# A change to a kernel

A Trainium2 kernel in raw Bass. Each change is traced through the code before it is run; then its result is given, and at the end why.

## The inputs

From the reference program:

~~~python
D_MODEL = 1024
BATCH = 1
SEQ = 1024
DEPTH = 1
DEC_BATCH = 1
DEC_SEQ = 512
PAST_LEN = 128
D_FF = 2816
N_HEADS_A = 8
N_KV_A = 2
HEAD_DIM_A = 64
GROUP_A = N_HEADS_A // N_KV_A
WINDOW = 128
BLOCK = 128
N_HEADS_B = 8
Q_LORA = 256
KV_LORA = 128
NOPE_B = 64
ROPE_B = 32
QK_DIM_B = NOPE_B + ROPE_B
V_DIM_B = 64
ROPE_THETA = 10000.0
EPS = 1e-6
A_Q = N_HEADS_A * HEAD_DIM_A
A_KV = N_KV_A * HEAD_DIM_A
IN_WIDTH = A_Q + 2 * A_KV + Q_LORA + KV_LORA + ROPE_B
MIX_WIDTH = N_HEADS_A * HEAD_DIM_A + N_HEADS_B * V_DIM_B
N_MOD = 9
kernel_name = "hymba_swa_mla_macaron_adaln_encoder"
_drawn_inputs = setup_inputs
def setup_inputs(seed: int = 0) -> dict:
    key = jax.random.key(seed)
    ks = jax.random.split(key, 32)
    f32 = jnp.float32
    def nrm(k, shape, std):
        return jax.random.normal(k, shape, f32) * std
    def gain(k, dim):
        return 1.0 + 0.02 * jax.random.normal(k, (DEPTH, dim), f32)
    L = DEPTH
    return {
        "x_prompt": nrm(ks[0], (BATCH, SEQ, D_MODEL), 1.0),
        "x_sample": nrm(ks[1], (DEC_BATCH, DEC_SEQ, D_MODEL), 1.0),
        "c_prompt": nrm(ks[2], (BATCH, D_MODEL), 1.0),
        "c_sample": nrm(ks[3], (DEC_BATCH, D_MODEL), 1.0),
        "ada_w": nrm(ks[4], (L, D_MODEL, N_MOD * D_MODEL), D_MODEL ** -0.5),
        "ada_b": nrm(ks[5], (L, N_MOD * D_MODEL), 0.02),
        "ffn1_norm": gain(ks[6], D_MODEL),
        "ffn1_wg": nrm(ks[7], (L, D_MODEL, D_FF), D_MODEL ** -0.5),
        "ffn1_wu": nrm(ks[8], (L, D_MODEL, D_FF), D_MODEL ** -0.5),
        "ffn1_wd": nrm(ks[9], (L, D_FF, D_MODEL), D_FF ** -0.5),
        "mix_norm": gain(ks[10], D_MODEL),
        "w_in": nrm(ks[11], (L, D_MODEL, IN_WIDTH), D_MODEL ** -0.5),
        "swa_q_norm": gain(ks[12], HEAD_DIM_A),
        "swa_k_norm": gain(ks[13], HEAD_DIM_A),
        "swa_sink": nrm(ks[14], (L, N_HEADS_A), 0.5),
        "mla_q_lora_norm": gain(ks[15], Q_LORA),
        "mla_w_uq": nrm(ks[16], (L, Q_LORA, N_HEADS_B * QK_DIM_B), Q_LORA ** -0.5),
        "mla_kv_lora_norm": gain(ks[17], KV_LORA),
        "mla_w_ukv": nrm(ks[18], (L, KV_LORA, N_HEADS_B * (NOPE_B + V_DIM_B)), KV_LORA ** -0.5),
        "mla_q_norm": gain(ks[19], QK_DIM_B),
        "mla_k_norm": gain(ks[20], QK_DIM_B),
        "w_out": nrm(ks[21], (L, MIX_WIDTH, D_MODEL), MIX_WIDTH ** -0.5),
        "ffn2_norm": gain(ks[22], D_MODEL),
        "ffn2_wg": nrm(ks[23], (L, D_MODEL, D_FF), D_MODEL ** -0.5),
        "ffn2_wu": nrm(ks[24], (L, D_MODEL, D_FF), D_MODEL ** -0.5),
        "ffn2_wd": nrm(ks[25], (L, D_FF, D_MODEL), D_FF ** -0.5),
        "final_norm": gain(ks[26], D_MODEL),
    }
def setup_inputs(seed=0):
    import zlib
    import numpy as np
    out = dict(_drawn_inputs(seed))
    spreads = {}
    factors = {'ffn1_norm': 6.682,
     'mix_norm': 8.0,
     'swa_q_norm': 8.0,
     'swa_k_norm': 8.0,
     'swa_sink': 8.0,
     'mla_q_lora_norm': 8.0,
     'mla_kv_lora_norm': 8.0,
     'mla_q_norm': 8.0,
     'mla_k_norm': 8.0,
     'ffn2_norm': 7.522,
     'final_norm': 2.823}
    for name, (base, spread) in spreads.items():
        noise = np.random.default_rng([zlib.crc32(name.encode()), seed]).standard_normal(out[name].shape)
        drawn = base * np.exp(spread * noise) if base else spread * noise
        out[name] = __import__('jax').numpy.asarray(drawn.astype(out[name].dtype))
    for name, factor in factors.items():
        out[name] = (out[name] * factor).astype(out[name].dtype)
    return out
~~~

## The kernel

This version passes the check below. Parts that the changes do not touch are left out, as marked.

~~~python
from contextlib import ExitStack
import concourse.bass as bass
import numpy as np
from concourse import mybir
F32 = mybir.dt.float32
F32R = mybir.dt.float32r
BF16 = mybir.dt.bfloat16
ALU = mybir.AluOpType
ACT = mybir.ActivationFunctionType
AX_X = mybir.AxisListType.X
P = 128
D = 1024
KD = D // P
S_PROMPT, S_SAMPLE = 1024, 512
TOK = S_PROMPT + S_SAMPLE
CH = 512
NCH = TOK // CH
NT = TOK // P
TPC = CH // P
F = 2816
FT = F // P
N_MOD = 9
NJ = N_MOD * KD
# ... lines 24 to 26 left out
QKB = NOPE + ROPE
QL, KVL = 256, 128
W_IN = HA * DA + 2 * KVA * DA + QL + KVL + ROPE
SH1, SC1, G1, SH2, SC2, G2, SH3, SC3, G3 = range(N_MOD)
ROW_G = NJ
ROW_QL = ROW_G + 3 * KD
ROW_KVL = ROW_QL + QL // P
ROW_QN = ROW_KVL + 1
ROW_KN = ROW_QN + 1
# ... lines 36 to 41 stand in the diff
            return ctx.enter_context(nc.semaphore(name))
        def sb(scope, name, shape, dt=F32):
            return scope.enter_context(nc.sbuf_tensor(name, shape, dt))
        PS = ctx.enter_context(nc.psum_tensor("PS", [P, 8, 512], F32))
        ident = sb(ctx, "ident", [P, P])
        ones = sb(ctx, "ones", [P, P])
# ... lines 48 to 79 stand in the diff
        x_out = sb(s4, "x_out", [P, 2, KD, P])
        y_sb = sb(s4, "y_sb", [P, 2, D])
        y_sq = sb(s4, "y_sq", [P, D])
        fgain = sb(s4, "fgain", [P, D])
        s4.close()
        sW.close()
        sA = ExitStack()
        q_ring = sb(sA, "q_ring", [P, QR, 2, CH], F32R)
        k_hi = sb(sA, "k_hi", [P, 2 * S_PROMPT], F32R)
        k_lo = sb(sA, "k_lo", [P, 2 * S_PROMPT], F32R)
        vv = sb(sA, "vv", [P, 2, S_PROMPT // P, 2, VB + 2])
# ... lines 91 to 161 left out
        row_plan = [(io["ada_b"].rearrange("a (r m) -> (a r) m", m=P), 0, NJ, P),
                    (io["ffn1_norm"].rearrange("a (r m) -> (a r) m", m=P), ROW_G, KD, P),
                    (io["mix_norm"].rearrange("a (r m) -> (a r) m", m=P), ROW_G + KD, KD, P),
                    (io["ffn2_norm"].rearrange("a (r m) -> (a r) m", m=P), ROW_G + 2 * KD, KD, P),
                    (io["mla_q_lora_norm"].rearrange("a (r m) -> (a r) m", m=P), ROW_QL, QL // P, P),
                    (io["mla_kv_lora_norm"], ROW_KVL, 1, P),
                    (io["mla_q_norm"][:, 0:NOPE], ROW_QN, 1, NOPE),
                    (io["mla_k_norm"][:, 0:NOPE], ROW_KN, 1, NOPE),
                    (io["c_prompt"].rearrange("a (r m) -> (a r) m", m=P), ROW_C, KD, P),
                    (io["c_sample"].rearrange("a (r m) -> (a r) m", m=P), ROW_C + KD, KD, P)]
        rows_landed = sem("rows_landed")
        consts_landed = sem("consts_landed")
        consts_set = sem("consts_set")
# ... lines 175 to 186 stand in the diff
        sq_used = sem("sq_used")
        root_ready = sem("root_ready")
        rstd_ready = sem("rstd_ready")
        xn_ready = sem("xn_ready")
        hi_ready = sem("hi_ready")
        h_ready = sem("h_ready")
        raw_landed = [sem(f"raw_landed{i}") for i in range(2)]
# ... lines 194 to 196 left out
        silu_done = sem("silu_done")
        prod_done = sem("prod_done")
        hid_hi_done = sem("hid_hi_done")
        hid_ready = sem("hid_ready")
        acc_done = sem("acc_done")
# ... lines 202 to 214 left out
        def start_counts(eng, owner):
            for s in Steps.made:
                if s.owner == owner:
                    eng.sem_inc(s.sem, 4 * len(s.steps))
# ... lines 219 to 262 left out
        block = ctx.enter_context(nc.Block())
        RS, WS, DS = 2, 3, 2
        NPAIR = FT // 2
        UNITS = 6
        PER_FFN = NPAIR * UNITS
        STEPS = NCH * 4 + NCH * KD
        def gu_step(f, it, n, c):
            return it * STEPS + (f * NPAIR * STEPS + STEPS + n * NCH + c + 1)
        def down_step(f, it, i):
# ... lines 272 to 282 stand in the diff
                        src = (wg, wu)[n % 2][:, :, bass.ds((it * 2 + n // 2) * P, P)]
                        dst = raw[:, n % RS, :].rearrange("p (k m) -> p k m", k=KD)
                    else:
# ... lines 286 to 326 stand in the diff
                        for t in range(2):
                            w = slice(m * P, (m + 1) * P)
                            col = slice(c * CH, (c + 1) * CH)
# ... lines 330 to 482 stand in the diff
                dve.memset(eps_col[:, i:i + 1], EPS * n)
# ... lines 484 to 510 stand in the diff
            for i in range(N_MW):
                if i >= RS:
                    sp.wait_ge(mw_ready, i - RS + 1)
                src, n = mix_pieces[i][0], mix_pieces[i][1]
                sp.dma_start(raw[:, i % RS, 0:n], src).then_inc(mw_landed[i % RS], 16)
        def mix_weight_hi(act):
            act.wait_ge(ffn_steps, gu_step(0, NPAIR - 1, 3, NCH - 1))
            for i in range(N_MW):
                _, n, hi, lo = mix_pieces[i]
                act.wait_ge(mw_landed[i % RS], 16 * (i // RS + 1))
                act.activation(hi, raw[:, i % RS, 0:n], ACT.Copy).then_inc(mw_hi_ready, 1)
        def mix_weight_lo(pool):
            for i in range(N_MW):
                _, n, hi, lo = mix_pieces[i]
                pool.wait_ge(mw_hi_ready, i + 1)
                pool.tensor_tensor(lo, raw[:, i % RS, 0:n], hi.bitcast(F32), ALU.subtract).then_inc(mw_ready, 1)
# ... lines 527 to 540 left out
        def pe_latent(pe, u):
            pe.wait_ge(vZ.sem, vZ.at(u, "ckv"))
            pe.wait_ge(aN.sem, aN.at(min(u + 1, NT - 1) if isinstance(u, int) else u + 1, "root"))
# ... lines 544 to 583 left out
        def act_n1(act, u):
            act.wait_ge(gN.sem, gN.at(u - 1, "h_lo"))
            act.activation(xs[:, :, :], XT[:, :, tok(u)], ACT.Square).then_inc(*aN.tick("square"))
# ... lines 587 to 591 left out
        def act_n3(act, u):
            act.wait_ge(vN.sem, vN.at(u, "h"))
            act.wait_ge(pZ.sem, pZ.at(u - 1, "z"))
            act.activation(ht_hi[:, :, :], hn[:, :, :], ACT.Copy).then_inc(*aN.tick("h_hi"))
# ... lines 596 to 604 left out
        def act_z2(act, u):
# ... lines 606 to 620 left out
            act.activation(krr[:, bass.ds(u, 1), :], kr_r[:, :].unsqueeze(1), ACT.Copy).then_inc(*aZ.tick("kr_kept"))
# ... lines 622 to 628 left out
        def act_m(act, u):
# ... lines 630 to 634 left out
            act.activation(s2_, PS[:, 6:8, 0:384], ACT.Square).then_inc(*aM.tick("q_copied"))
# ... lines 636 to 638 left out
            act.activation(vb_sb[:, :, 0:VB], kv[:, :, NOPE:NOPE + VB], ACT.Copy).then_inc(*aM.tick("v_copied"))
            act.wait_ge(vM.sem, vM.at(u, "q_sum"))
            act.activation(m_sq[:, :, 0:NOPE], kv[:, :, 0:NOPE], ACT.Square).then_inc(*aM.tick("k_square"))
            act.activation(st[:, 16:24], st[:, 16:24], ACT.Sqrt, bias=eps_col[:, 2:3]).then_inc(*aM.tick("q_root"))
# ... lines 643 to 645 left out
        def act_t(act, u):
            act.wait_ge(pT_.sem, pT_.at(u, "qT"))
            act.wait_ge(mq_written, (u - 1) * 32 + 64)
            act.activation(qT_st[:, 0, :, :].rearrange("p (b h) t -> p b (h t)", b=2), PS[0:QKB, 4:6, :], ACT.Copy,
                           scale=par[0:QKB, ROW_QN:ROW_QN + 1]).then_inc(*aT.tick("qT"))
            act.wait_ge(pT_.sem, pT_.at(u, "kT"))
            act.wait_ge(mk_written, (u - 1) * 32 + 64)
            act.activation(kT_st[:, 0, :, :].rearrange("p (b h) t -> p b (h t)", b=2), PS[0:QKB, 6:8, :], ACT.Copy,
                           scale=par[0:QKB, ROW_KN:ROW_KN + 1]).then_inc(*aT.tick("kT"))
# ... lines 655 to 662 left out
            dve.wait_ge(vN.sem, vN.at(u, "rstd"))
# ... lines 664 to 870 left out
        for first, n in seqs:
# ... lines 872 to 876 left out
        for seq, (first, n) in enumerate(seqs):
# ... lines 878 to 1036 left out
        def act_turn(act, un):
            if un.u in turn_no:
                act.wait_ge(o_turned, turn_no[un.u] + 1)
                dst, src = o_place(H_hi, un)
# ... lines 1041 to 1106 left out
        def dve_turn(dve, un):
            if un.u in turn_no:
                dve.wait_ge(o_hi_done, turn_no[un.u] + 1)
                dst, src = o_place(H_lo, un)
# ... lines 1111 to 1149 left out
        def attention_loads(sp):
# ... lines 1151 to 1178 left out
            def load_k(seq, head):
                first, n = seqs[seq]
# ... lines 1181 to 1190 left out
            def load_v(seq, pair):
                first, n = seqs[seq]
# ... lines 1193 to 1228 left out
        def wo_split_hi(act):
            act.wait_ge(o_turned, len(turns_out))
            with act.Fori(0, KD // 2) as it:
                for n in range(2):
                    act.wait_ge(wo_landed[n], it * 16 + 16)
                    act.wait_ge(wo_done, it * 6 + (3 * n + 3))
                    act.activation(W_hi[:, n, :], raw[:, n, :], ACT.Copy).then_inc(wo_hi, 1)
        def wo_split_lo(pool):
            pool.sem_inc(wo_ready, 2)
# ... lines 1238 to 1242 left out
        def wo_pe(pe):
            pe.wait_ge(o_lo_done, len(turns_out))
            with pe.Fori(0, KD // 2) as it:
                for n in range(2):
                    pe.wait_ge(wo_ready, it * 2 + (n + 3))
                    for c in range(NCH):
                        pe.wait_ge(wo_added, it * 6 + (3 * n + c + 1))
                        for k in range(KD):
                            w, col = slice(k * P, (k + 1) * P), slice(c * CH, (c + 1) * CH)
# ... lines 1252 to 1254 left out
        def wo_dve(dve):
            with dve.Fori(0, KD // 2) as it:
                for n in range(2):
                    for c in range(NCH):
                        dve.wait_ge(wo_done, it * 6 + (3 * n + c + 1 + 6))
                        xt = XT[:, bass.ds(it * 2 + n, 1), c * CH:(c + 1) * CH]
                        dve.scalar_tensor_tensor(out=xt, in0=PS[:, 3 * n + c, :].unsqueeze(1),
                                                 scalar=hgate[:, 1, bass.ds(it * 2 + n, 1), c:c + 1], in1=xt,
                                                 op0=ALU.mult, op1=ALU.add).then_inc(wo_added, 1)
        def last_pe(pe):
            pe.sem_inc(y_turned, 2)
# ... lines 1266 to 1282 left out
        def last_dve(dve):
            dve.sem_inc(y_scaled, 2)
            dve.wait_ge(fgain_landed, 16)
            with dve.Fori(0, NT // 2) as it:
                for n in range(2):
                    dve.wait_ge(y_turned, it * 2 + (n + 1))
                    dve.tensor_copy(x_out[:, n, :, :], XT[:, :, bass.ds((it * 2 + n) * P, P)]).then_inc(x_staged, 1)
                for n in range(2):
                    dve.wait_ge(y_root, it * 2 + (n + 1))
                    dve.reciprocal(y_st[:, n, 1:2], y_st[:, n, 1:2]).then_inc(y_rstd, 1)
# ... lines 1293 to 1297 left out
        def last_dma(sp):
            sp.wait_ge(acc_done, DS + 2 * NPAIR * NCH * KD)
            sp.dma_start(fgain[:, :], io["final_norm"][0, :].partition_broadcast(P)).then_inc(fgain_landed, 16)
            sp.sem_inc(y_written[0], 16)
            sp.sem_inc(y_written[1], 16)
            for y, first, tiles in ((io["y_prompt"], 0, S_PROMPT // P), (io["y_sample"], S_PROMPT // P, S_SAMPLE // P)):
                with sp.Fori(0, tiles // 2) as it:
                    for n in range(2):
                        sp.wait_ge(y_scaled, it * 2 + (first + n + 3))
                        sp.dma_start(y[0, bass.ds((it * 2 + n) * P, P), :], y_sb[:, n, :]).then_inc(y_written[n], 16)
            for n in range(2):
                sp.wait_ge(y_written[n], 16 + 16 * NT // 2)
        @block.sync
        def _(sp):
            sp.sem_inc(va_written, 16)
            sp.sem_inc(sw_written, 16)
            sp.sem_inc(vb_written, 16)
            sp.sem_inc(mq_written, 32)
            sp.sem_inc(mk_written, 32)
# ... lines 1317 to 1321 left out
            wo_loads(sp)
            sp.wait_ge(wo_ready, KD + 2)
            ffn_loads(sp, 1)
            last_dma(sp)
        @block.tensor
        def _(pe):
# ... lines 1328 to 1334 stand in the diff
            wo_pe(pe)
            norm_pe(pe, 1)
            ffn_pe(pe, 1)
            last_pe(pe)
        @block.scalar
# ... lines 1340 to 1346 stand in the diff
            attention_act(act)
            wo_split_hi(act)
            act.wait_ge(wo_done, 6 + KD * NCH)
            act.wait_ge(wo_added, 6 + KD * NCH)
            norm_act(act, 1)
            ffn_act(act, 1)
            last_act(act)
        @block.vector
        def _(dve):
# ... lines 1356 to 1363 stand in the diff
            norm_dve(dve, 1)
            ffn_dve(dve, 1)
            last_dve(dve)
        @block.gpsimd
        def _(pool):
            start_counts(pool, "pool")
            pool.sem_inc(w_ready, RS)
# ... lines 1371 to 1394 left out
def kernel(**inputs):
# ... lines 1396 to 1398 left out
    arrays, io = {}, {}
    def given(name, a):
        arrays[f"in_{name}"] = a
        io[name] = nc.dram_tensor(f"in_{name}", a.shape, mybir.dt.from_np(a.dtype), kind="ExternalInput").ap()
# ... lines 1403 to 1406 left out
    for name, s in (("y_prompt", S_PROMPT), ("y_sample", S_SAMPLE)):
        io[name] = nc.dram_tensor(f"out_{name}", (1, s, D), F32, kind="ExternalOutput").ap()
# ... lines 1409 to 1411 left out
~~~

## The check

Each version is built for the chip and then run in the instruction-level simulator with its race detector on. The run must end, and the outputs must be finite and agree with the reference within bounds. A version can fail by a data race, a semaphore race, a deadlock, NaN or inf, wrong values, a read of memory that it has not written, or a refusal by the build. The simulator fills memory that was never written with NaN and refuses most reads of bytes that still belong to an earlier tile.

## Change 1, to the kernel above

~~~diff
--- before.py
+++ after.py
@@ -36,6 +36,11 @@
 ROW_C = ROW_KN + 1
 NROW = ROW_C + 2 * KD
 QR, PR, MR = 4, 3, 5
+AR = 3
+ADA_FIRST = 3 * KD
+ADA_ITS = 8
+ADA_PER = (NJ - ADA_FIRST) // ADA_ITS
+ADA_AT = (1, 2, 3, 7, 8, 9)
 def build(nc, io):
     with ExitStack() as ctx:
         def sem(name):
@@ -48,32 +53,39 @@
         eps_col = sb(ctx, "eps_col", [P, 3])
         par = sb(ctx, "par", [P, NROW])
         mod = sb(ctx, "mod", [P, NJ, NCH])
-        hscale = sb(ctx, "hscale", [P, 3, KD, NCH])
-        hgate = sb(ctx, "hgate", [P, 3, KD, NCH])
+        by_block = mod[:, :, :].rearrange("p (b r k) c -> p b r k c", b=3, r=3)
+        hscale, hgate = by_block[:, :, 1, :, :], by_block[:, :, 2, :, :]
         y_st = sb(ctx, "y_st", [P, 2, 2])
+        silu_c = sb(ctx, "silu_c", [P, KD, 2])
         XT = sb(ctx, "XT", [P, KD, TOK])
         s0 = ExitStack()
-        ADA_SLOTS = 6
-        ada_w_sb = sb(s0, "ada_w_sb", [P, ADA_SLOTS, KD, CH])
+        ada_w_sb = sb(s0, "ada_w_sb", [P, 2, KD, NCH, CH])
         s0.close()
         sH = ExitStack()
         H_hi = sb(sH, "H_hi", [P, KD, TOK], F32R)
         H_lo = sb(sH, "H_lo", [P, KD, TOK], F32R)
+        s1 = ExitStack()
+        XR = 4
+        x_in = sb(s1, "x_in", [P, XR, D])
+        s1.close()
         sW = ExitStack()
         W_hi = sb(sW, "W_hi", [P, 3, KD * P], F32R)
         W_lo = sb(sW, "W_lo", [P, 3, KD * P], F32R)
         raw = sb(sW, "raw", [P, 2, KD * P])
-        tmp = sb(sW, "tmp", [P, 2, CH])
+        ada_r = sb(sW, "ada_r", [P, AR, 2, P])
+        ada_acc = sb(sW, "ada_acc", [P, 2, 2, P])
         s2 = ExitStack()
         rows = sb(s2, "rows", [P, P])
-        silu_c = sb(s2, "silu_c", [P, 2, KD])
-        x_in = sb(s2, "x_in", [P, 2, D])
+        ada_row = sb(s2, "ada_row", [2, 2, CH])
         x_sq = sb(s2, "x_sq", [P, 2, CH])
-        rstd = sb(s2, "rstd", [P, CH])
+        rstd = sb(s2, "rstd", [P, NCH, CH])
         xn = sb(s2, "xn", [P, 2, CH])
         s2.close()
         s3 = ExitStack()
         hid_hi = sb(s3, "hid_hi", [P, 2, TOK], F32R)
+        s3t = ExitStack()
+        hid_g = sb(s3t, "hid_g", [P, 2, TOK])
+        s3t.close()
         hid_lo = sb(s3, "hid_lo", [P, 2, TOK], F32R)
         s3.close()
         s4 = ExitStack()
@@ -175,12 +187,16 @@
         par_psum = sem("par_psum")
         par_ready = sem("par_ready")
         silu_ready = sem("silu_ready")
-        x_landed = [sem(f"x_landed{i}") for i in range(2)]
+        x_landed = [sem(f"x_landed{i}") for i in range(XR)]
         x_turned = sem("x_turned")
         x_kept_v = sem("x_kept_v")
         x_kept_s = sem("x_kept_s")
-        ada_landed = [sem(f"ada_landed{i}") for i in range(ADA_SLOTS)]
-        ada_used = sem("ada_used")
+        ada_landed = [sem(f"ada_landed{i}") for i in range(6)]
+        ada_used, ada_kept, ada_turned = sem("ada_used"), sem("ada_kept"), sem("ada_turned")
+        ada_r_landed = [sem(f"ada_r_landed{i}") for i in range(AR)]
+        ada_chain = sem("ada_chain")
+        ada_red, ada_mod_kept = sem("ada_red"), sem("ada_mod_kept")
+        gate_ready = sem("gate_ready")
         mod_copied = sem("mod_copied")
         mod_ready = sem("mod_ready")
         sq_ready = sem("sq_ready")
@@ -272,11 +288,29 @@
             return it * STEPS + (f * NPAIR * STEPS + STEPS + 4 * NCH + i + 1)
         def pair_start(f, it):
             return it * STEPS + (f * NPAIR * STEPS + STEPS)
+        def ffn_rounds(eng, f, body):
+            if f == 1:
+                with eng.Fori(0, NPAIR) as it:
+                    body(it, False)
+                return
+            body(0, False)
+            with eng.Fori(1, 1 + ADA_ITS) as it:
+                body(it, True)
+            with eng.Fori(1 + ADA_ITS, NPAIR) as it:
+                body(it, False)
+        def ada_unit(it, r):
+            return it * ADA_PER + (r - ADA_PER)
+        def ada_load(sp, it, r):
+            for q in range(KD // 2):
+                i = r * (KD // 2) + q
+                sp.wait_ge(ada_chain, ada_unit(it, r) * KD + (2 * q - 2 * AR + 2 + 2 * AR))
+                src = ada_src[:, 2 * q:2 * q + 2, bass.ds((ada_unit(it, r) + ADA_FIRST) * P, P)]
+                sp.dma_start(ada_r[:, i % AR, :, :], src).then_inc(ada_r_landed[i % AR], 16)
         def ffn_loads(sp, f):
             wg, wu, wd = (io[f"ffn{f + 1}_{w}"][0] for w in ("wg", "wu", "wd"))
             wg = wg.rearrange("(k p) f -> p k f", p=P)
             wu = wu.rearrange("(k p) f -> p k f", p=P)
-            with sp.Fori(0, NPAIR) as it:
+            def body(it, ada):
                 for n in range(UNITS):
                     sp.wait_ge(w_ready, it * UNITS + (f * PER_FFN + n + 1))
                     if n < 4:
@@ -286,41 +320,77 @@
                         src = wd[bass.ds((it * 2 + n - 4) * P, P), :]
                         dst = raw[:, n % RS, :]
                     sp.dma_start(dst, src).then_inc(raw_landed[n % RS], 16)
+                    if n == 1 and f == 0 and isinstance(it, int):
+                        for b in range(4, 6):
+                            ada_block_load(sp, b)
+                    for r in ((), (), (0,), (), (1, 2), (3, 4, 5))[n] if ada else ():
+                        ada_load(sp, it, r)
+            ffn_rounds(sp, f, body)
         def ffn_split_hi(act, f, it, n):
             act.wait_ge(raw_landed[n % RS], (it * (UNITS // RS) + (f * PER_FFN + n - n % RS) // RS + 1) * 16)
             act.wait_ge(ffn_steps, pair_start(f, it - 1) + 4 * NCH if n == 0 else
                         pair_start(f, it) + (0, 0, 0, NCH, 2 * NCH, 3 * NCH)[n])
             act.activation(W_hi[:, n % WS, :], raw[:, n % RS, :], ACT.Copy).then_inc(w_hi_ready, 1)
+        def ada_sum(dve, it, r):
+            a = r % 2
+            dve.wait_ge(ada_red, ada_unit(it, r) + 1)
+            for k in range(KD):
+                i = r * (KD // 2) + k // 2
+                if k % 2 == 0:
+                    dve.wait_ge(ada_r_landed[i % AR], it * (ADA_PER * (KD // 2) // AR * 16) +
+                                 (i // AR + 1 - ADA_PER * (KD // 2) // AR) * 16)
+                if k > 0:
+                    dve.wait_ge(ada_chain, ada_unit(it, r) * KD + (k + 2 * AR))
+                for s in range(2):
+                    acc_, w, c = ada_acc[:, a, s, :], ada_r[:, i % AR, k % 2, :], silu_c[:, k, s:s + 1]
+                    if k == 0:
+                        mm = dve.tensor_scalar(acc_, w, c, None, ALU.mult)
+                    else:
+                        mm = dve.scalar_tensor_tensor(out=acc_, in0=w, scalar=c, in1=acc_, op0=ALU.mult, op1=ALU.add)
+                mm.then_inc(ada_chain, 1)
         def ffn_split_lo(pool, f):
             base = f * PER_FFN
-            with pool.Fori(0, NPAIR) as it:
+            def body(it, ada):
                 for n in range(UNITS):
                     pool.wait_ge(w_hi_ready, it * UNITS + (base + n + 1))
                     pool.tensor_tensor(W_lo[:, n % WS, :], raw[:, n % RS, :], W_hi[:, n % WS, :].bitcast(F32),
                                        ALU.subtract).then_inc(w_ready, 1)
+            ffn_rounds(pool, f, body)
         def three_pass(pe, out, w_hi, w_lo, m_hi, m_lo, first, last):
             pe.matmul(out, w_hi, m_hi, start=first, stop=False)
             pe.matmul(out, w_hi, m_lo, start=False, stop=False)
             return pe.matmul(out, w_lo, m_hi, start=False, stop=last)
+        def ada_reduce(pe, it, r):
+            if r == 0:
+                pe.wait_ge(acc_done, it * (NCH * KD) + DS)
+            pe.wait_ge(ada_chain, ada_unit(it, r) * KD + (KD + 2 * AR))
+            for s in range(2):
+                mm = pe.matmul(PS[:, 6, 2 * r + s:2 * r + s + 1], ada_acc[:, r % 2, s, :], ones[:, 0:1],
+                               start=True, stop=True)
+            mm.then_inc(ada_red, 1)
         def ffn_pe(pe, f):
-            with pe.Fori(0, NPAIR) as it:
+            def body(it, ada):
                 for n in range(4):
                     t, role = n // 2, n % 2
                     pe.wait_ge(w_ready, it * UNITS + (f * PER_FFN + n + 1 + RS))
                     for c in range(NCH):
                         if n == 0:
                             pe.wait_ge(h_ready, (f * NCH + c + 2) * KD)
-                        pe.wait_ge((silu_done, prod_done)[role], it * 6 + (f * FT * NCH + t * NCH + c + 1))
+                        pe.wait_ge((silu_done, hid_ready)[role], it * 6 + (f * FT * NCH + t * NCH + c + 1))
                         for k in range(KD):
                             col = slice(c * CH, (c + 1) * CH)
                             w = slice(k * P, (k + 1) * P)
                             mm = three_pass(pe, PS[:, 3 * role + c, :], W_hi[:, n % WS, w], W_lo[:, n % WS, w],
                                             H_hi[:, k, col], H_lo[:, k, col], k == 0, k == KD - 1)
                         mm.then_inc(ffn_steps, 1)
+                        if ada and n * NCH + c in ADA_AT:
+                            ada_reduce(pe, it, ADA_AT.index(n * NCH + c))
                 for t in range(2):
                     pe.wait_ge(w_ready, it * UNITS + (f * PER_FFN + 5 + t + RS))
+                if ada:
+                    pe.wait_ge(ada_mod_kept, it)
                 for c in range(NCH):
-                    pe.wait_ge(hid_ready, it * 6 + (f * FT * NCH + NCH + c + 1 + 2))
+                    pe.wait_ge(hid_ready, it * 6 + (f * FT * NCH + NCH + c + 1 + 3))
                     for m in range(KD):
                         i = c * KD + m
                         pe.wait_ge(acc_done, it * (NCH * KD) + (f * NPAIR * NCH * KD + i + 1))
@@ -330,153 +400,254 @@
                             mm = three_pass(pe, PS[:, 6 + i % DS, :], W_hi[:, 1 + t, w], W_lo[:, 1 + t, w],
                                             hid_hi[:, t, col], hid_lo[:, t, col], t == 0, t == 1)
                         mm.then_inc(ffn_steps, 1)
+            ffn_rounds(pe, f, body)
         def ffn_act(act, f):
-            with act.Fori(0, NPAIR) as it:
+            def body(it, ada):
                 for n in range(4):
-                    ffn_split_hi(act, f, it, n)
+                    if f == 1 or n == 3 or not isinstance(it, int):
+                        ffn_split_hi(act, f, it, n)
                 for t in range(2):
                     for c in range(NCH + 1):
                         if c < NCH:
-                            i = t * NCH + c
                             act.wait_ge(ffn_steps, gu_step(f, it, 2 * t, c))
-                            act.wait_ge(hid_ready, it * 6 + (f * FT * NCH + i + 1))
-                            act.activation(tmp[:, i % 2, :], PS[:, c, :], ACT.Silu).then_inc(silu_done, 1)
+                            act.activation(hid_g[:, t, c * CH:(c + 1) * CH], PS[:, c, :], ACT.Silu).then_inc(silu_done, 1)
                         if c > 0:
                             i = t * NCH + c - 1
                             act.wait_ge(prod_done, it * 6 + (f * FT * NCH + i + 1 + 3))
                             if i == 0:
                                 act.wait_ge(ffn_steps, pair_start(f, it))
-                            act.activation(hid_hi[:, t, (c - 1) * CH:c * CH], tmp[:, i % 2, :],
+                            act.activation(hid_hi[:, t, (c - 1) * CH:c * CH], PS[:, 3 + c - 1, :],
                                            ACT.Copy).then_inc(hid_hi_done, 1)
                     if t == 0:
                         ffn_split_hi(act, f, it, 4)
                         ffn_split_hi(act, f, it, 5)
+            ffn_rounds(act, f, body)
+        def ada_mods(dve, it):
+            dve.wait_ge(ada_red, it * ADA_PER + 2)
+            out = PS[:, 6, 0:2 * ADA_PER].rearrange("p (j s) -> p j s", s=2)
+            for c in range(NCH):
+                mm = dve.tensor_tensor(mod[:, bass.ds(it * ADA_PER + (ADA_FIRST - ADA_PER), ADA_PER), c],
+                                       out[:, :, int(c * CH >= S_PROMPT)],
+                                       par[:, bass.ds(it * ADA_PER + (ADA_FIRST - ADA_PER), ADA_PER)], ALU.add)
+            mm.then_inc(ada_mod_kept, 1)
         def ffn_dve(dve, f):
             g = 2 * f
-            with dve.Fori(0, NPAIR) as it:
+            def body(it, ada):
                 for t in range(2):
+                    for r in range(3 * t, 3 * t + 3) if ada else ():
+                        ada_sum(dve, it, r)
                     for c in range(NCH):
                         i = t * NCH + c
                         dve.wait_ge(silu_done, it * 6 + (f * FT * NCH + i + 1 + 3))
                         dve.wait_ge(ffn_steps, gu_step(f, it, 2 * t + 1, c))
-                        dve.tensor_tensor(tmp[:, i % 2, :], tmp[:, i % 2, :], PS[:, 3 + c, :],
-                                          ALU.mult).then_inc(prod_done, 1)
+                        col = slice(c * CH, (c + 1) * CH)
+                        dve.tensor_tensor(PS[:, 3 + c, :], hid_g[:, t, col], PS[:, 3 + c, :], ALU.mult).then_inc(prod_done, 1)
                         dve.wait_ge(hid_hi_done, it * 6 + (f * FT * NCH + i + 1))
-                        col = slice(c * CH, (c + 1) * CH)
-                        dve.tensor_tensor(hid_lo[:, t, col], tmp[:, i % 2, :], hid_hi[:, t, col].bitcast(F32),
+                        dve.tensor_tensor(hid_lo[:, t, col], PS[:, 3 + c, :], hid_hi[:, t, col].bitcast(F32),
                                           ALU.subtract).then_inc(hid_ready, 1)
+                        if ada and i == NCH:
+                            ada_mods(dve, it)
                 for i in range(NCH * KD):
                     c, m = i // KD, i % KD
                     dve.wait_ge(ffn_steps, down_step(f, it, i))
                     xt = XT[:, m, c * CH:(c + 1) * CH]
                     dve.scalar_tensor_tensor(out=xt, in0=PS[:, 6 + i % DS, :], scalar=hgate[:, g, m, c:c + 1], in1=xt,
                                              op0=ALU.mult, op1=ALU.add).then_inc(acc_done, 1)
+            ffn_rounds(dve, f, body)
+        def later_mods(dve):
+            dve.wait_ge(ada_mod_kept, ADA_ITS)
+            for b in (1, 2):
+                for c in range(NCH):
+                    sc, g = (SC1, SC2, SC3)[b] * KD, (G1, G2, G3)[b] * KD
+                    dve.scalar_tensor_tensor(out=hscale[:, b, :, c], in0=mod[:, sc:sc + KD, c], scalar=1.0,
+                                             in1=par[:, ROW_G + b * KD:ROW_G + (b + 1) * KD],
+                                             op0=ALU.add, op1=ALU.mult)
+                    mm = dve.tensor_scalar(hgate[:, b, :, c], mod[:, g:g + KD, c], (0.5, 1.0, 0.5)[b], None, ALU.mult)
+            mm.then_inc(gate_ready, 1)
+            dve.wait_ge(gate_ready, 2)
+        def sums_act(act, f, c):
+            i, col = f * NCH + c, slice(c * CH, (c + 1) * CH)
+            for j, k in enumerate((4, 5, 6, 7, 0, 1, 2, 3)):
+                if f == 0 and j == 4:
+                    act.wait_ge(x_kept_v, 2 + TPC * (c + 1))
+                act.wait_ge(sq_used, i * KD + (j + 1))
+                act.activation(x_sq[:, j % 2, :], XT[:, k, col], ACT.Square).then_inc(sq_ready, 1)
+        def root_act(act, f, c):
+            i = f * NCH + c
+            act.wait_ge(sq_used, i * KD + (KD + 2))
+            act.activation(rstd[:, c, :], PS[:, 6, :], ACT.Sqrt, bias=eps_col[:, 0:1],
+                           scale=1.0 / D).then_inc(root_ready, 1)
+        def sums_pe(pe, f, c):
+            i = f * NCH + c
+            pe.wait_ge(root_ready, i + 1)
+            for j in range(KD):
+                pe.wait_ge(sq_ready, i * KD + (j + 1))
+                pe.matmul(PS[:, 6, :], ones[:, :], x_sq[:, j % 2, :], start=(j == 0),
+                          stop=(j == KD - 1)).then_inc(sq_used, 1)
+        def root_dve(dve, f, c):
+            i = f * NCH + c
+            dve.wait_ge(root_ready, i + 2)
+            dve.reciprocal(rstd[:, c, :], rstd[:, c, :]).then_inc(rstd_ready, 1)
+        def apply_act(act, f, c):
+            i, col = f * NCH + c, slice(c * CH, (c + 1) * CH)
+            for k in range(KD):
+                act.wait_ge(xn_ready, i * KD + (k + 1))
+                act.activation(H_hi[:, k, col], xn[:, k % 2, :], ACT.Identity,
+                               bias=mod[:, (SH1, SH3)[f] * KD + k, c:c + 1]).then_inc(hi_ready, 1)
+        def apply_dve(dve, f, c):
+            i, col = f * NCH + c, slice(c * CH, (c + 1) * CH)
+            dve.wait_ge(rstd_ready, i + 1)
+            for k in range(KD + 1):
+                if k < KD:
+                    dve.wait_ge(h_ready, (i + 1) * KD + max(k - 1, 0))
+                    dve.scalar_tensor_tensor(out=xn[:, k % 2, :], in0=XT[:, k, col],
+                                             scalar=hscale[:, 2 * f, k, c:c + 1], in1=rstd[:, c, :],
+                                             op0=ALU.mult, op1=ALU.mult).then_inc(xn_ready, 1)
+                if k > 0:
+                    j = k - 1
+                    dve.wait_ge(hi_ready, i * KD + (j + 1))
+                    dve.scalar_tensor_tensor(out=H_lo[:, j, col], in0=xn[:, j % 2, :],
+                                             scalar=mod[:, (SH1, SH3)[f] * KD + j, c:c + 1],
+                                             in1=H_hi[:, j, col].bitcast(F32),
+                                             op0=ALU.add, op1=ALU.subtract).then_inc(h_ready, 1)
         def norm_act(act, f):
-            n = f * NCH
-            with act.Fori(0, NCH) as c:
-                col = bass.ds(c * CH, CH)
-                for k in range(KD):
-                    act.wait_ge(sq_used, (c + n) * KD + (k + 1))
-                    act.activation(x_sq[:, k % 2, :], XT[:, k, col], ACT.Square).then_inc(sq_ready, 1)
-                act.wait_ge(sq_used, (c + n) * KD + (KD + 2))
-                act.wait_ge(h_ready, (c + n + 1) * KD)
-                act.activation(rstd[:, :], PS[:, 6, :], ACT.Sqrt, bias=eps_col[:, 0:1],
-                               scale=1.0 / D).then_inc(root_ready, 1)
-                for k in range(KD):
-                    act.wait_ge(xn_ready, (c + n) * KD + (k + 1))
-                    act.activation(H_hi[:, k, col], xn[:, k % 2, :], ACT.Identity,
-                                   bias=mod[:, (SH1, SH3)[f] * KD + k, bass.ds(c, 1)]).then_inc(hi_ready, 1)
+            for c in range(NCH):
+                sums_act(act, f, c)
+                root_act(act, f, c)
+                apply_act(act, f, c)
         def norm_pe(pe, f):
-            n = f * NCH
-            with pe.Fori(0, NCH) as c:
-                pe.wait_ge(root_ready, c + (n + 1))
-                for k in range(KD):
-                    pe.wait_ge(sq_ready, (c + n) * KD + (k + 1))
-                    pe.matmul(PS[:, 6, :], ones[:, :], x_sq[:, k % 2, :], start=(k == 0),
-                              stop=(k == KD - 1)).then_inc(sq_used, 1)
+            for c in range(NCH):
+                sums_pe(pe, f, c)
         def norm_dve(dve, f):
-            n = f * NCH
-            with dve.Fori(0, NCH) as c:
-                col = bass.ds(c * CH, CH)
-                dve.wait_ge(root_ready, c + (n + 2))
-                dve.reciprocal(rstd[:, :], rstd[:, :]).then_inc(rstd_ready, 1)
-                dve.wait_ge(rstd_ready, c + (n + 1))
-                for k in range(KD + 1):
-                    if k < KD:
-                        dve.wait_ge(h_ready, (c + n + 1) * KD + max(k - 1, 0))
-                        dve.scalar_tensor_tensor(out=xn[:, k % 2, :], in0=XT[:, k, col],
-                                                 scalar=hscale[:, 2 * f, k, bass.ds(c, 1)], in1=rstd[:, :],
-                                                 op0=ALU.mult, op1=ALU.mult).then_inc(xn_ready, 1)
-                    if k > 0:
-                        j = k - 1
-                        dve.wait_ge(hi_ready, (c + n) * KD + (j + 1))
-                        dve.scalar_tensor_tensor(out=H_lo[:, j, col], in0=xn[:, j % 2, :],
-                                                 scalar=mod[:, (SH1, SH3)[f] * KD + j, bass.ds(c, 1)],
-                                                 in1=H_hi[:, j, col].bitcast(F32),
-                                                 op0=ALU.add, op1=ALU.subtract).then_inc(h_ready, 1)
-        ADA_G = NJ * P // CH
+            for c in range(NCH):
+                root_dve(dve, f, c)
+                apply_dve(dve, f, c)
         ada_src = io["ada_w"][0].rearrange("(k p) n -> p k n", p=P)
+        def ada_home(b):
+            return (b % 2, b // 2) if b < 4 else (b - 4, 2)
+        def ada_block_load(sp, b):
+            half, c = ada_home(b)
+            sp.dma_start(ada_w_sb[:, half, :, c, :], ada_src[:, :, b * CH:(b + 1) * CH]).then_inc(ada_landed[b], 16)
         def start_loads(sp):
             sp.wait_ge(consts_set, 1)
             for src, r0, nr, w in row_plan:
                 sp.dma_start(rows[r0:r0 + nr, 0:w], src).then_inc(rows_landed, 16)
             sp.dma_start(ident[:, :], io["ident"]).then_inc(consts_landed, 16)
-            for x, first, tiles in ((io["x_prompt"], 0, S_PROMPT // P), (io["x_sample"], S_PROMPT // P, S_SAMPLE // P)):
-                with sp.Fori(0, tiles // 2) as it:
-                    for i in range(2):
-                        sp.wait_ge(x_turned, it * 2 + (first + i + 1))
-                        sp.dma_start(x_in[:, i, :], x[0, bass.ds((it * 2 + i) * P, P), :]).then_inc(x_landed[i], 16)
-            with sp.Fori(0, ADA_G // ADA_SLOTS) as it:
-                for i in range(ADA_SLOTS):
-                    sp.wait_ge(ada_used, it * ADA_SLOTS + (i + 1))
-                    sp.dma_start(ada_w_sb[:, i, :, :], ada_src[:, :, bass.ds((it * ADA_SLOTS + i) * CH, CH)]) \
-                      .then_inc(ada_landed[i], 16)
+            for t in range(NT):
+                x, r = (io["x_prompt"], t * P) if t < S_PROMPT // P else (io["x_sample"], t * P - S_PROMPT)
+                if t >= XR:
+                    sp.wait_ge(x_turned, 2 + t - XR + 1)
+                sp.dma_start(x_in[:, t % XR, :], x[0, r:r + P, :]).then_inc(x_landed[t % XR], 16)
+            for b in range(4):
+                ada_block_load(sp, b)
+        def x_turn(pe, c):
+            for t in range(c * TPC, (c + 1) * TPC):
+                i = t % 2
+                pe.wait_ge(x_landed[t % XR], (t // XR + 1) * 16)
+                pe.wait_ge(x_kept_v, t + 1)
+                pe.wait_ge(x_kept_s, t + 1)
+                for k in range(KD):
+                    mm = pe.transpose(PS[:, 2 * i + k // 4, (k % 4) * P:(k % 4 + 1) * P],
+                                      x_in[:, t % XR, k * P:(k + 1) * P], ident[:, :])
+                mm.then_inc(x_turned, 1)
+        def ada_bank(b):
+            return (7, 4)[b % 2]
+        def ada_block(pe, b):
+            half, c = ada_home(b)
+            pe.wait_ge(ada_landed[b], 16)
+            if b == 1:
+                pe.wait_ge(par_ready, 1)
+            if b >= 2:
+                pe.wait_ge(ada_kept, b - 1)
+            for k in range(KD):
+                mm = pe.matmul(PS[0:2, ada_bank(b), :], silu_c[:, k, :], ada_w_sb[:, half, k, c, :],
+                               start=(k == 0), stop=(k == KD - 1))
+            mm.then_inc(ada_used, 1)
+        def ada_turn(pe, b):
+            pe.wait_ge(ada_kept, b + 1)
+            if b >= 4:
+                pe.wait_ge(root_ready, NCH + 1)
+            for j in range(CH // P):
+                o = (b * (CH // P) + j) * 2
+                mm = pe.transpose(PS[:, 5 if b < 4 else 6, o:o + 2], ada_row[:, b % 2, j * P:(j + 1) * P], ident[0:2, 0:2])
+            mm.then_inc(ada_turned, 1)
         def start_pe(pe):
             pe.sem_inc(x_turned, 2)
-            pe.sem_inc(ada_used, ADA_SLOTS)
             pe.sem_inc(sq_used, 2)
             pe.sem_inc(ffn_steps, STEPS)
+            pe.sem_inc(ada_red, 2)
             pe.wait_ge(rows_landed, 16 * len(row_plan))
             pe.wait_ge(consts_landed, 16)
             pe.transpose(PS[:, 4, 0:NROW], rows[0:NROW, :], ident[0:NROW, 0:NROW]).then_inc(par_psum, 1)
-            with pe.Fori(0, NT // 2) as it:
-                for i in range(2):
-                    pe.wait_ge(x_landed[i], (it + 1) * 16)
-                    pe.wait_ge(x_kept_v, it * 2 + (i + 1))
-                    pe.wait_ge(x_kept_s, it * 2 + (i + 1))
-                    for k in range(KD):
-                        mm = pe.transpose(PS[:, 2 * i + k // 4, (k % 4) * P:(k % 4 + 1) * P],
-                                          x_in[:, i, k * P:(k + 1) * P], ident[:, :])
-                    mm.then_inc(x_turned, 1)
+            x_turn(pe, 0)
+            x_turn(pe, 1)
+            sums_pe(pe, 0, 0)
+            x_turn(pe, 2)
             pe.wait_ge(silu_ready, 1)
-            with pe.Fori(0, ADA_G // ADA_SLOTS) as it:
-                for i in range(ADA_SLOTS):
-                    pe.wait_ge(ada_landed[i], (it + 1) * 16)
-                    for j in range(CH // P):
-                        for k in range(KD):
-                            mm = pe.matmul(PS[:, 5, bass.ds((it * ADA_SLOTS + i) * (2 * CH // P) + 2 * j, 2)],
-                                           ada_w_sb[:, i, k, j * P:(j + 1) * P], silu_c[:, :, k],
-                                           start=(k == 0), stop=(k == KD - 1))
-                    mm.then_inc(ada_used, 1)
+            ada_block(pe, 0)
+            sums_pe(pe, 0, 1)
+            ada_block(pe, 1)
+            ada_turn(pe, 0)
+            sums_pe(pe, 0, 2)
+            for b in range(2, 6):
+                ada_block(pe, b)
+                if b != 4:
+                    ada_turn(pe, b - 1)
+                if b % 2 == 1:
+                    ada_turn(pe, b)
+        def x_keep(act, c):
+            for t in range(c * TPC, (c + 1) * TPC):
+                act.wait_ge(x_turned, t + 3)
+                act.activation(XT[:, 4:8, t * P:(t + 1) * P],
+                               PS[:, 2 * (t % 2) + 1, :].rearrange("p (k m) -> p k m", k=4), ACT.Copy) \
+                   .then_inc(x_kept_s, 1)
+        def ada_keep(act, b):
+            act.wait_ge(ada_used, b + 1)
+            if b >= 2:
+                act.wait_ge(ada_turned, b - 1)
+            act.activation(ada_row[:, b % 2, :], PS[0:2, ada_bank(b), :], ACT.Copy).then_inc(ada_kept, 1)
         def start_act(act):
             act.sem_inc(x_kept_s, 2)
             act.sem_inc(silu_done, 3)
             act.sem_inc(root_ready, 1)
             act.wait_ge(par_psum, 1)
-            act.activation(silu_c[:, :, :], PS[:, 4, ROW_C:ROW_C + 2 * KD].rearrange("p (s k) -> p s k", s=2),
-                           ACT.Silu).then_inc(silu_ready, 1)
-            with act.Fori(0, NT // 2) as it:
-                for i in range(2):
-                    act.wait_ge(x_turned, it * 2 + (i + 3))
-                    act.activation(XT[:, 4:8, bass.ds((it * 2 + i) * P, P)],
-                                   PS[:, 2 * i + 1, :].rearrange("p (k m) -> p k m", k=4), ACT.Copy) \
-                       .then_inc(x_kept_s, 1)
+            act.activation(silu_c[:, :, :].rearrange("p k s -> p s k"),
+                           PS[:, 4, ROW_C:ROW_C + 2 * KD].rearrange("p (s k) -> p s k", s=2), ACT.Silu) \
+               .then_inc(silu_ready, 1)
+            x_keep(act, 0)
+            x_keep(act, 1)
+            sums_act(act, 0, 0)
+            root_act(act, 0, 0)
+            x_keep(act, 2)
+            sums_act(act, 0, 1)
+            root_act(act, 0, 1)
+            ada_keep(act, 0)
+            sums_act(act, 0, 2)
+            ada_keep(act, 1)
+            root_act(act, 0, 2)
+            ada_keep(act, 2)
+            ada_keep(act, 3)
             act.wait_ge(mod_ready, 1)
+            apply_act(act, 0, 0)
+            act.wait_ge(x_turned, NT + 2)
+            ffn_split_hi(act, 0, 0, 0)
+            ffn_split_hi(act, 0, 0, 1)
+            ada_keep(act, 4)
+            apply_act(act, 0, 1)
+            ada_keep(act, 5)
+            apply_act(act, 0, 2)
+            ffn_split_hi(act, 0, 0, 2)
+        def x_keep_dve(dve, c):
+            for t in range(c * TPC, (c + 1) * TPC):
+                dve.wait_ge(x_turned, t + 3)
+                dve.tensor_copy(XT[:, 0:4, t * P:(t + 1) * P],
+                                PS[:, 2 * (t % 2), :].rearrange("p (k m) -> p k m", k=4)).then_inc(x_kept_v, 1)
         def start_dve(dve):
             dve.sem_inc(x_kept_v, 2)
+            dve.sem_inc(ada_chain, 2 * AR)
             dve.sem_inc(prod_done, 3)
             dve.sem_inc(h_ready, KD)
-            dve.sem_inc(hid_ready, 2)
+            dve.sem_inc(hid_ready, 3)
             dve.sem_inc(acc_done, 2)
             dve.memset(ones[:, :], 1.0)
             for i, n in enumerate((1, DA, QKB)):
@@ -484,27 +655,38 @@
             dve.memset(rows[:, :], 1.0).then_inc(consts_set, 1)
             dve.wait_ge(silu_ready, 1)
             dve.tensor_copy(par[:, :], PS[:, 4, 0:NROW]).then_inc(par_ready, 1)
-            with dve.Fori(0, NT // 2) as it:
-                for i in range(2):
-                    dve.wait_ge(x_turned, it * 2 + (i + 3))
-                    dve.tensor_copy(XT[:, 0:4, bass.ds((it * 2 + i) * P, P)],
-                                    PS[:, 2 * i, :].rearrange("p (k m) -> p k m", k=4)).then_inc(x_kept_v, 1)
+            x_keep_dve(dve, 0)
+            x_keep_dve(dve, 1)
+            root_dve(dve, 0, 0)
+            x_keep_dve(dve, 2)
+            root_dve(dve, 0, 1)
+            root_dve(dve, 0, 2)
             dve.wait_ge(par_ready, 1)
-            dve.wait_ge(ada_used, ADA_SLOTS + ADA_G)
-            out = PS[:, 5, 0:2 * NJ].rearrange("p (j s) -> p j s", s=2)
+            dve.wait_ge(ada_turned, 4)
+            out = PS[:, 5, 0:2 * ADA_FIRST].rearrange("p (j s) -> p j s", s=2)
             for c in range(NCH):
-                dve.tensor_tensor(mod[:, :, c], out[:, :, int(c * CH >= S_PROMPT)], par[:, 0:NJ],
-                                  ALU.add).then_inc(mod_copied, 1)
-            dve.wait_ge(mod_copied, NCH)
-            for b in range(3):
-                for c in range(NCH):
-                    sc, g = (SC1, SC2, SC3)[b] * KD, (G1, G2, G3)[b] * KD
-                    dve.scalar_tensor_tensor(out=hscale[:, b, :, c], in0=mod[:, sc:sc + KD, c], scalar=1.0,
-                                             in1=par[:, ROW_G + b * KD:ROW_G + (b + 1) * KD],
-                                             op0=ALU.add, op1=ALU.mult)
-                    mm = dve.tensor_scalar(hgate[:, b, :, c], mod[:, g:g + KD, c], (0.5, 1.0, 0.5)[b], None, ALU.mult)
+                mm = dve.tensor_tensor(mod[:, 0:2 * KD, c], out[:, 0:2 * KD, int(c * CH >= S_PROMPT)], par[:, 0:2 * KD], ALU.add)
+            mm.then_inc(mod_copied, 1)
+            dve.wait_ge(mod_copied, 1)
+            for c in range(NCH):
+                mm = dve.scalar_tensor_tensor(out=hscale[:, 0, :, c], in0=mod[:, SC1 * KD:(SC1 + 1) * KD, c], scalar=1.0,
+                                              in1=par[:, ROW_G:ROW_G + KD], op0=ALU.add, op1=ALU.mult)
             mm.then_inc(mod_ready, 1)
             dve.wait_ge(mod_ready, 1)
+            apply_dve(dve, 0, 0)
+            apply_dve(dve, 0, 1)
+            dve.wait_ge(ada_used, 6)
+            apply_dve(dve, 0, 2)
+            dve.wait_ge(ada_turned, 6)
+            out = PS[:, 6, 0:2 * ADA_FIRST].rearrange("p (j s) -> p j s", s=2)
+            for c in range(NCH):
+                mm = dve.tensor_tensor(mod[:, 2 * KD:3 * KD, c], out[:, 2 * KD:3 * KD, int(c * CH >= S_PROMPT)],
+                                       par[:, 2 * KD:3 * KD], ALU.add)
+            mm.then_inc(mod_copied, 1)
+            dve.wait_ge(mod_copied, 2)
+            mm = dve.tensor_scalar(hgate[:, 0, :, :], mod[:, G1 * KD:(G1 + 1) * KD, :], 0.5, None, ALU.mult)
+            mm.then_inc(gate_ready, 1)
+            dve.wait_ge(gate_ready, 1)
         WP = W_IN // 2
         def mix_weight_loads(sp):
             sp.wait_ge(w_ready, PER_FFN + RS)
@@ -1328,7 +1510,6 @@
             start_counts(pe, "pe")
             pe.sem_inc(wo_done, 6)
             start_pe(pe)
-            norm_pe(pe, 0)
             ffn_pe(pe, 0)
             mix_pe(pe)
             attention_pe(pe)
@@ -1340,7 +1521,6 @@
         def _(act):
             start_counts(act, "act")
             start_act(act)
-            norm_act(act, 0)
             ffn_act(act, 0)
             mix_weight_hi(act)
             mix_act(act)
@@ -1356,8 +1536,8 @@
             start_counts(dve, "dve")
             dve.sem_inc(wo_added, 6)
             start_dve(dve)
-            norm_dve(dve, 0)
             ffn_dve(dve, 0)
+            later_mods(dve)
             mix_dve(dve)
             attention_dve(dve)
             wo_dve(dve)
~~~

### Trace

1. Hunks in order.
- Constants AR=3, ADA_FIRST=24, ADA_ITS=8, ADA_PER=6, ADA_AT.
- `hscale` and `hgate` become views of `mod`; `silu_c` becomes [P,KD,2]; `ada_w_sb` is [P,2,KD,NCH,CH] under H; `x_in` has 4 slots under W; `tmp` gives way to `ada_r`/`ada_acc`; `ada_row` is added; `rstd` is per chunk; `hid_g` aliases `hid_lo`.
- New semaphores are made.
- FFN: rounds 0, 1–8, 9–10. Products move to PSUM banks 3–5; ada sums run on DVE and reduces on PE bank 6.
- Norm is split into sums/root/apply; start functions interleave six ada blocks (banks 7/4, turned into 5/6).
- `norm_*(…, 0)` calls go and `later_mods` arrives.

2. Space. Small tensors take 512+512+32+480+864+32+64 = 2496 (rounded to 32). XT 49152 and H 98304 give 149952. sW is 12288+12288+8192+3072+2048 = 37888. s3 and s4 are 24576 each, not at once. The peak is 212416 against about 212,800 (about 208 KiB), so it fits by about 400 bytes. The s2 sum, 512+4096+4096+6144+4096 = 18944, is smaller.

3. Does H overwrite live ada blocks? `ada_w_sb` is 98304 bytes, half 0 exactly H_hi and half 1 H_lo, with the same (k, c) layout. Blocks 0,1 sit on chunk 0, 2,3 on chunk 1, 4,5 on chunk 2. Applying chunks 0 and 1 follows `mod_ready`, which follows `ada_turned` ≥ 4, after PE block 3. Chunk 2 follows `ada_used` ≥ 6 on DVE, and `ada_keep(act, 5)` on ACT. All three are covered.

4. `x_in` (16384 bytes) covers W_hi and W_lo slot 0; raw starts at 24576. ACT waits `x_turned` ≥ 14 = 2+12 before the first split, and Pool follows `w_hi_ready`. Reloading tile 4 waits x_turned ≥ 3, that is tile 0 turned; tile 11 waits 10, tile 7 turned.

5. Does `sums_act` read XT before the copies land? DVE's half waits `x_kept_v` ≥ 6, 10, 14. ACT's own half, chunk 0: `x_keep(1)` at t=7 waited for PE's t=7, which waited for tile 5. Chunk 1 similarly sees tile 9. Chunk 2 is read after chunk 1's sums, whose `sq_used` waits rest on ACT squares that completed behind the tile 11 copy on a FIFO engine. Ordered.

6. Start banks. Block 1 in bank 4 waits `par_ready`, and PE already waited `silu_ready`. Block b≥2 waits `ada_kept` ≥ b-1, the reader of b-2. `ada_row` slot b%2 is rewritten after `ada_turned` ≥ b-1. Turns 4,5 write bank 6 columns 32..47 after root_ready ≥ 4 (1+3 roots). DVE reads bank 5 columns 0..31 and bank 6 columns 32..47, all written. Each of six turns is issued once: 0; 1; 2,3; 4,5.

7. Start cycle? PE: x0 x1 s0 x2 b0 s1 b1 t0 s2 b2 t1 b3 t2 t3 b4 b5 t4 t5. ACT: x0 x1 s0 r0 x2 s1 r1 k0 s2 k1 r2 k2 k3, mod_ready, apply 0, splits 0,1, k4, apply 1, k5, apply 2. t0 needs k0, which needs b0 and r1: both earlier. k3 needs turned ≥ 2 and b3. b4 needs its DMA, issued after raw n=1, whose w_ready ≥ 2 is preset. DVE apply 1 waits only on ACT after k4. No cycle.

8. Does `hid_g` overwrite `rstd` or `xn` still in use? hid_g starts at s2 offset 12288 and xn at 14848. DVE's last H_lo reads xn after ACT has gone on. ACT first does `ffn_split_hi` n=3, waiting ffn_steps ≥ 39; PE's n=0, c=2 waited `h_ready` ≥ 32 = 8+24. That closes it; f=1 has the same split first.

9. FFN ring. `hid_g[t,c]` overwrites the previous hid_lo, which PE's down matmuls read; the silu waits this round's gu step, later in PE order. DVE writes hid_lo after its own product, seen through `hid_hi_done`. Banks 3+c go PE, DVE (ffn_steps), ACT (`prod_done`, preset 3), DVE (`hid_hi_done`), then PE again by `hid_ready` ≥ i+1 with preset 3. Down, c=0: hid_ready ≥ 7 = 3+4. Each DVE operation has one PSUM input.

10. Ada ring. Piece g waits chain ≥ 2g+2; preset 6 means piece g-3 is consumed. Landed at it=1, i=0: 128+(1-8)*16 = 16; at it=8, i=23: 1024+0 = 1024 = 64 uses of 16. Each k>0 waits the previous step: 8u+k+6. `ada_acc` slot reuse waits `ada_red` ≥ u+1, preset 2, so u-2 is reduced. PE waits 8u+14.

11. Bank 6 in FFN. Reduce r=0 waits acc_done ≥ 24·it+2, all earlier adds. `ada_mods` waits ada_red ≥ 6·it+2, all six. PE down waits `ada_mod_kept` ≥ it. Each reduce starts with start=True: the Trainium skill (PSUM) says this clears bits, not data, so earlier columns survive. Sum over p of acc[p,m] lands on partition m, correct; columns written are 6·it+18, from 24 up to 71.

12. Deadlock in the round? SP issues ada r=0 after raw n=2, r=1,2 after n=4, r=3..5 after n=5. Raw n=5 needs split 3, which needs PE n=0 c=2, after reduce 0, needing sum 0 only. DVE sum 2 needs reduce 0; t=0 products need PE n=1, past reduce 2. Split 5 needs n=2 c=2, past reduce 3, needing sum 3: its load follows raw n=5, already issued. Sum 5 needs reduce 3. Reduce 5 follows n=3 c=0, needing t=0's hid_ready. `ada_mods` comes after t=1 c=0. No cycle. At it=1, SP at n=2 holds for DVE sum 0, which needs round 0's downs, whose weights are already loaded.

13. Aliased modulation. Scale and gate are transformed in place once per block; mod_copied, ada_mod_kept and gate_ready separate write from read on DVE. Block 0's gate waits turned ≥ 6 and mod_copied ≥ 2. Shift rows are untouched. In the mixer the DVE follows `later_mods`; its lines using block 1 are left out.

14. Second norm: root_ready ≥ 4, sq_used from 26, h_ready from 32 match i=3. `rstd` has its own chunk slot, so the removed h_ready wait is not needed.

15. No fault follows from the printed lines. The riskiest access is `hid_g` over live `xn`/`rstd`, closed by the n=3 split's wait in `ffn_split_hi`; next are the tight space and unseen mixer lines. The forecast is a pass.

Verdict before the run: it passes the check (chance of passing: 84 in 100).

### Result

The version passed the check. It also gave the right result on a Trainium2 chip.

## Why change 1 passed

A near version failed with a data race:

~~~text
PsumBankConflict: PSUM bank conflict (core 0): DVE READ(PS) and the earlier PE WRITE(PS) both use PSUM bank 5, partitions 0-31, and nothing orders them: the earlier instruction is PE instruction #180 and engine DVE is only synchronized with PE instructions through #169.
Prior Instruction I-1241 :  PE Matmult out=[dt.float32@PS_set+2588:[[4096, 128], [1, 2]]] in=[dt.float32@ident_set:[[128, 2], [1, 2]], dt.float32@ada_row_set+768:[[1024, 2], [1, 128]]] start_tensor_calc=True stop_tensor_calc=True is_transpose=True tile_size=(32, 128) tile_position=(0, 0) 
[cut]
~~~

From that version to this one:

~~~diff
--- before.py
+++ after.py
@@ -566,7 +566,9 @@
         def ada_turn(pe, b):
             pe.wait_ge(ada_kept, b + 1)
+            if b >= 4:
+                pe.wait_ge(root_ready, NCH + 1)
             for j in range(CH // P):
                 o = (b * (CH // P) + j) * 2
-                mm = pe.transpose(PS[:, 5, o:o + 2], ada_row[:, b % 2, j * P:(j + 1) * P], ident[0:2, 0:2])
+                mm = pe.transpose(PS[:, 5 if b < 4 else 6, o:o + 2], ada_row[:, b % 2, j * P:(j + 1) * P], ident[0:2, 0:2])
             mm.then_inc(ada_turned, 1)
         def start_pe(pe):
@@ -590,8 +592,8 @@
             for b in range(2, 6):
                 ada_block(pe, b)
-                ada_turn(pe, b - 1)
-                if b == 3:
-                    ada_turn(pe, 3)
-            ada_turn(pe, 5)
+                if b != 4:
+                    ada_turn(pe, b - 1)
+                if b % 2 == 1:
+                    ada_turn(pe, b)
         def x_keep(act, c):
             for t in range(c * TPC, (c + 1) * TPC):
@@ -677,4 +679,5 @@
             apply_dve(dve, 0, 2)
             dve.wait_ge(ada_turned, 6)
+            out = PS[:, 6, 0:2 * ADA_FIRST].rearrange("p (j s) -> p j s", s=2)
             for c in range(NCH):
                 mm = dve.tensor_tensor(mod[:, 2 * KD:3 * KD, c], out[:, 2 * KD:3 * KD, int(c * CH >= S_PROMPT)],
~~~

The easiest place to break is the point where DVE reads PSUM bank 5 after `dve.wait_ge(ada_turned, 4)`. That is safe only if PE writes no more of bank 5 until the read ends. Here turns 0 to 3 write it once each, before that count is met, and 4 and 5 use bank 6.

The near version ran `ada_turn(pe, b - 1)` for every b plus `if b == 3: ada_turn(pe, 3)`, so b = 4 turned block 3 again. The repeat waited only for `ada_kept` ≥ 4, already met. The message fits: `PS_set+2588` is 2560 + 28, block 3 with j = 2, and `ada_row_set+768` is slot 1, j = 2. After #169, block 4's eight matmuls and three transposes reach #180. `if b != 4:` removes the repeat.

Without the repeat, turn 4 waits for `ada_kept` ≥ 5, and ACT's copy follows `mod_ready`, so DVE's first read is over. The bank 6 move matters for the later read: FFN's first bank 5 matmuls need only the preset `hid_ready` and could meet a bank 5 read (not run). In bank 6, the first down pass waits for `hid_ready` ≥ 7, after it.

The rule, from the message and the PSUM page: two engines' accesses to one bank and quadrant must be ordered.

The trace in hindsight. The forecast was right. Step 6 decided it: six turns issued once each, bank 5 read by DVE (at `ada_turned` ≥ 4, in step 3), turns 4 and 5 in bank 6; step 7 lists the same order. Step 11 begins bank 6 at the reduces and leaves untested DVE's read of turns 4 and 5 against round 0's down matmuls; `hid_ready` ≥ 7 orders them. The pass settles the tight space of step 2 and the ring counts of steps 10 to 12. Step 13 rests on left-out mixer lines for block 1's uses.

To carry over. When a loop is rearranged so that one engine counts PSUM writes for another to read, list the calls for every trip, check that none is repeated, and check that no write after the awaited count can fall in the bank being read until the read ends.
